# A change to a kernel

A Trainium2 kernel in raw Bass. Each change is traced through the code before it is run; then its result is given, and at the end why.

## The inputs

From the reference program:

~~~python
D_MODEL = 1024
BATCH = 1
SEQ = 256
DEPTH = 1
HEAD_DIM = 64
SCALE = HEAD_DIM ** -0.5
NEG_INF = -1e30
EPS = 1e-6
A_GROUPS = ((128, 1), (512, 4), (2048, 16))
A_HEADS_PER_GROUP = 4
A_HEADS = A_HEADS_PER_GROUP * len(A_GROUPS)
A_WIDTH = A_HEADS * HEAD_DIM
A_OUT = A_HEADS_PER_GROUP * HEAD_DIM
A_BLOCK = max(w // d for w, d in A_GROUPS)
LRU_WIDTH = D_MODEL // 2
LRU_BLOCKS = 8
LRU_BLOCK_DIM = LRU_WIDTH // LRU_BLOCKS
CONV_WIDTH = 4
LRU_C = 8.0
C_HEADS = 8
C_WIDTH = C_HEADS * HEAD_DIM
MOBA_BLOCK = 256
MOBA_TOPK = 3
MOBA_Q_CHUNK = 32
REL_BUCKETS = 32
REL_MAX_DIST = 2048
REL_HEADS = A_HEADS + C_HEADS
FFN_HIDDEN = -(-8 * D_MODEL // (3 * 256)) * 256
IN_SIZES = (A_WIDTH, A_WIDTH, A_WIDTH, LRU_WIDTH, LRU_WIDTH, C_WIDTH, C_WIDTH, C_WIDTH, 3 * D_MODEL)
IN_COLS = sum(IN_SIZES)
DEPTH_2 = 2
ROPE_THETA = 10000.0
Q_BLOCK = 128
A_HEADS_2 = 8
A_KV_HEADS = 2
A_WINDOW = 128
B_HEADS = 4
IDX_HEADS = 4
IDX_DIM = 64
IDX_TOPK_MAX = 256
C_HEADS_2 = 4
C_NOPE = 64
def setup_inputs(seed=0):
    out = dict(first_inputs(seed))
    for name, value in second_inputs(seed + 1).items():
        if name != "x":
            out[name + "_2"] = value
    return out
def setup_inputs(seed=0):
    import zlib
    import numpy as np
    out = dict(_drawn_inputs(seed))
    spreads = {}
    factors = {'lru_ba': 8.0,
     'lru_bx': 6.514,
     'attn_sinks_2': 5.63,
     'c_q_norm_g_2': 4.216,
     'c_kv_norm_g_2': 8.0}
    for name, (base, spread) in spreads.items():
        noise = np.random.default_rng([zlib.crc32(name.encode()), seed]).standard_normal(out[name].shape)
        drawn = base * np.exp(spread * noise) if base else spread * noise
        out[name] = jnp.asarray(drawn.astype(out[name].dtype))
    for name, factor in factors.items():
        out[name] = (out[name] * factor).astype(out[name].dtype)
    return out
~~~

## The kernel

This version passes the check below. Parts that the changes do not touch are left out, as marked.

~~~python
import math
from contextlib import ExitStack
import numpy as np
import concourse.bass as bass
from concourse import mybir
F32 = mybir.dt.float32
F32R = mybir.dt.float32r
ALU = mybir.AluOpType
ACT = mybir.ActivationFunctionType
AX = mybir.AxisListType
P = 128
S = 256
TT = S // P
D = 1024
KD = D // P
NEG = -1e30
SEL = -3e38
HD = 64
A_HEADS, A_GROUPS, A_PER = 12, 3, 4
C_HEADS = 8
# ... lines 21 to 33 left out
IDX_TOPK = 64
C2_SCALE = 96 ** -0.5
ALPHA = (2 * LAYERS) ** 0.25
EPS_LN = 1e-5
# ... lines 38 to 46 stand in the diff
T_L = T_FFN + 3 * FFN_E
L_TILES = 54
PARTS = {("A", 0): 2, ("B", 0): 2, ("D", 0): 2}
def parts_of(kind, e):
# ... lines 51 to 75 left out
def moe_order():
    order, turned, paired, pair_in = [], {}, {}, {}
# ... lines 78 to 80 left out
        order.extend((kind, e, part) for part in range(parts_of(kind, e)))
# ... lines 82 to 126 left out
                add(i % RAW, 4 if kind == "P" else 2, pair_at, pair_tile(l, kind, e, part))
            else:
                add(i % RAW, 1 if kind == "D" else 2, at, moe_tile(l, kind, e, part))
# ... lines 130 to 144 left out
L_SINGLES = [(7, 512, 0), (9, 768, 1)]
# ... lines 146 to 203 left out
    def __init__(self, eng, sem, base=0, per=0, turn=0):
        self.eng, self.sem, self.base, self.per, self.turn, self.n = eng, sem, base, per, turn, 0
# ... lines 206 to 214 left out
def build(nc, I, out):
    with ExitStack() as ctx:
        def sb(name, shape, dt=F32):
            return ctx.enter_context(nc.sbuf_tensor(name, shape, dt))
        def sem(name):
            return ctx.enter_context(nc.semaphore(name))
        ps = ctx.enter_context(nc.psum_tensor("ps", [P, 8, 512], F32))
        def banks(a, b):
            return ps[:, a:b, :].rearrange("p a b -> p (a b)")
        raw = sb("raw", [P, 3, TW])
        whi = sb("whi", [P, 3, TW], F32R)
        wlo = sb("wlo", [P, 3, TW], F32R)
        act_both = sb("act_both", [P, KD, 2, S], F32R)
        act_hi, act_lo = act_both[:, :, 0, :], act_both[:, :, 1, :]
        mix_hi = sb("mix_hi", [P, 10, S], F32R)
        mix_lo = sb("mix_lo", [P, 10, S], F32R)
# ... lines 231 to 238 left out
        with nc.sbuf_tensor("arena", [P, arena_w], F32) as arena:
            pass
        moe_r = sb("moe_r", [P, arena_w], F32R)
        ident = cst[:, C_ID:C_ID + P]
        def carve(at, *shape):
            n = int(np.prod(shape))
            assert at + n <= arena_w
            v = arena[:, at:at + n]
            if len(shape) == 2:
                return v.rearrange("p (a b) -> p a b", a=shape[0])
            if len(shape) == 3:
                return v.rearrange("p (a b c) -> p a b c", a=shape[0], b=shape[1])
            return v
        R1, R2, R3 = 0, 30 * 256, 50 * 256
        qa = carve(R1, 6, S)
# ... lines 254 to 266 stand in the diff
        xbp = carve(R3, LC, LP)
        lru_th = gelu_t
        gb = carve(R3 + 1040, LC, S)
        xc = carve(R3 + 2064, LC, S)
        rr = carve(R3 + 3088, LC, S)
        ig = carve(R3 + 4112, LC, S)
        xn1 = carve(R3 + 16, TT, D)
        diag = carve(R3 + 16 + 2048, TT, P)
        g_rows = carve(R3 + 16 + 2048 + TT * P, P)[0:KD, :]
# ... lines 276 to 390 left out
        g_rows2 = sb("g_rows2", [2 * KD, P])
        squares = sb("squares", [P, 2 * TT])
        ext = pt[0:20, 0:512]
        gt_sb = pt[0:16, 0:S]
# ... lines 395 to 401 stand in the diff
        tr_full, tr_hi, tr_lo = sem("tr_full"), sem("tr_hi"), sem("tr_lo")
        var_ready, rstd_ready = sem("var_ready"), sem("rstd_ready")
        x_in, c_in, init_in, prm_in, lru_in, gln_in = ([sem("x_in0"), sem("x_in1")], sem("c_in"), sem("init_in"), sem("prm_in"),
                                                       sem("lru_in"), sem("gln_in"))
# ... lines 406 to 416 left out
        sc_full, l_ready, p_ready, pt_full, pt_ready, pv_full, o_ready = (
            sem("sc_full"), sem("l_ready"), sem("p_ready"), sem("pt_full"), sem("pt_ready"), sem("pv_full"), sem("o_ready"))
        lam_abs, lam_exp = sem("lam_abs"), sem("lam_exp")
        xc_ready, lru_full, lru_gates, la_ready, a_ready, om_ready, sq_ready, hb_ready, hb_hi, hb_lo = (
            sem("xc_ready"), sem("lru_full"), sem("lru_gates"), sem("la_ready"), sem("a_ready"), sem("om_ready"),
# ... lines 422 to 428 stand in the diff
        tb_full, tb_free, cn_hi, cn_lo = sem("tb_full"), sem("tb_free"), sem("cn_hi"), sem("cn_lo")
        idx_full, idx_relu, mask_ready = sem("idx_full"), sem("idx_relu"), sem("mask_ready")
        cn_var, cn_rstd, cn_ready = sem("cn_var"), sem("cn_rstd"), sem("cn_ready")
        ukv_full, ukv_sb, kcat_ready = sem("ukv_full"), sem("ukv_sb"), sem("kcat_ready")
# ... lines 433 to 442 left out
        g_sig = sem("g_sig")
# ... lines 444 to 459 left out
        def unit_first(u):
            if u < 8:
                i, t = u // 2, 1 - u % 2
                heads = [g * A_PER + i for g in range(A_GROUPS)]
                w = S if t else P
                return dict(t=t, w=w, n=3, low=[x % 2 for x in heads], joint=True, par=u % 2, slot=u % 4, probs=u % 2 * 768, one_bank=False, scale=SCALE,
                            q=[qa[64 * (x % 2):64 * (x % 2) + 64, x // 2, t * P:(t + 1) * P] for x in heads],
                            k=[ka[64 * (x % 2):64 * (x % 2) + 64, x // 2, 0:w] for x in heads],
                            v=[[va[:, kt, x * HD:(x + 1) * HD] for kt in range(w // P)] for x in heads],
                            bias=bias_a[:, :, i, S - w:S], out=o_a[:, t, i * HD:(i + 1) * HD])
            c = u - 8
            t, heads = (1, [2 * c, 2 * c + 1]) if c < 4 else (0, list(range(4 * (c - 4), 4 * (c - 4) + 4)))
            w = S if t else P
            return dict(t=t, w=w, n=len(heads), low=[x % 2 for x in heads], joint=False, par=u % 2, slot=u % 4, probs=u % 2 * 768, one_bank=False, scale=SCALE,
                        q=[qc[64 * (x % 2):64 * (x % 2) + 64, x // 2, t * P:(t + 1) * P] for x in heads],
                        k=[kc[64 * (x % 2):64 * (x % 2) + 64, x // 2, 0:w] for x in heads],
                        v=[[vc[:, kt, x * HD:(x + 1) * HD] for kt in range(w // P)] for x in heads],
                        bias=bias_c[:, heads[0]:heads[-1] + 1, S - w:S],
                        out=o_c[:, t, heads[0] * HD:(heads[-1] + 1) * HD])
# ... lines 479 to 522 left out
        def _(sp):
# ... lines 524 to 530 left out
            def load(c, v, n, src):
                if not isinstance(v, int):
                    apart(sp, hi_made, v * 3 + (c - 2))
                    sp.wait_ge(lo_made, v * 3 + (c - 2))
                else:
                    room(RAW_AT[c + 3 * v])
                d = raw_of(c, v)[:, 0:n]
                if len(src.shape) == 3:
                    d = d.rearrange("p (a b) -> p a b", a=src.shape[1])
                sp.dma_start(d, src).then_inc(raw_in[raw_slot(c + 3 * v) if isinstance(v, int) else c % 3], 16)
            w_in = I["w_in"][0].rearrange("(k p) c -> p k c", p=P)
# ... lines 542 to 548 stand in the diff
            for j in range(2):
                load(T_PC + j, 0, TW, I["p_c"][0].rearrange("(k p) c -> p k c", p=P)[:, :, j * 512:(j + 1) * 512])
            for j in range(4):
                load(T_WO + j, 0, TW, I["w_out"][0].rearrange("(a k p) c -> a p k c", k=2, p=P)[j])
            w_gu = I["w_gu"][0].rearrange("(k p) c -> p k c", p=P)
            w_dn = I["w_down"][0].rearrange("(a k p) c -> a p k c", k=2, p=P)
            load(T_FFN, 0, TW, w_gu[:, :, 0:256])
            load(T_FFN + 1, 0, TW, w_gu[:, :, FFN:FFN + 256])
# ... lines 557 to 567 left out
            def load_gate_up(n, row, k0, kk):
                room(RAW_AT[n])
                for i, w in enumerate(w_gate_up):
                    d = raw_of(n)[:, i * kk * 256:(i + 1) * kk * 256].rearrange("p (k c) -> p k c", k=kk)
                    sp.dma_start(d, w[row][:, k0 // 4, k0 % 4:k0 % 4 + kk, :]).then_inc(raw_in[raw_slot(n)], 16)
            for l in range(LAYERS):
# ... lines 574 to 600 left out
                def gate_up(e, half):
                    kind = "AB"[half]
                    kk = 4 // parts_of(kind, e)
# ... lines 604 to 608 left out
                        load(moe_tile(l, "D", e, part), 0, 2 * c, w_d[row(e)][:, :, part * c:(part + 1) * c])
                def pair_in(x, i):
                    n = pair_tile(l, "P", x, i)
# ... lines 612 to 632 left out
                        pair_tiles("D", MOE_SEQ[p - 2])
# ... lines 634 to 637 left out
            rows = out[0].rearrange("(t p) d -> p t d", p=P)
            sp.wait_ge(tok_ready, 8 * LAYERS - 2)
            sp.dma_start(rows[:, 0, :], x_tok[:, 0, :]).then_inc(out_done, 16)
            for half in range(2):
                cols = slice(half * 512, half * 512 + 512)
                sp.wait_ge(tok_ready, 8 * LAYERS - 1 + half)
                sp.dma_start(rows[:, 1, cols], x_tok[:, 1, cols]).then_inc(out_done, 16)
            sp.wait_ge(out_done, 48)
        @block.gpsimd
        def _(pool):
            link = Chain(pool, pool_seq)
# ... lines 649 to 662 left out
            for i, name in enumerate(("g_ffn", "g_final")):
                src = I[name] if len(I[name].shape) == 2 else I[name].rearrange("(a d) -> a d", a=1)
# ... lines 665 to 668 left out
            for bd, name in ((bd_a, "lru_wa"), (bd_x, "lru_wx")):
                src = I[name][0].rearrange("(c two) d e -> two d c e", two=2)
# ... lines 671 to 676 left out
            rows = bias_dram.ap()
            src = bass.AP(rows.tensor, 0, [[1, P], [2 * S, A_HEADS], [1, S]])
            pool.dma_start(bias_a.rearrange("p g i w -> p (g i) w"), src).then_inc(bias_in, 16)
            src = bass.AP(rows.tensor, A_HEADS * 2 * S, [[1, P], [2 * S, C_HEADS], [1, S]])
# ... lines 681 to 752 left out
        def _(pe):
            link = Chain(pe, pe_seq)
            def tile_ready(c, v=0):
                pe.wait_ge(lo_made, v * 3 + (c + 1))
            def three(o, ah, al, bh, bl, first, last):
                pe.matmul(o, ah, bh, start=first, stop=False)
                pe.matmul(o, ah, bl, start=False, stop=False)
                return pe.matmul(o, al, bh, start=False, stop=last)
            def cols_tile(c, v, bank, n, rows, parts=(0, 1)):
                tile_ready(c, v)
                s = c % 3
                wh = whi[:, s, 0:KD * n].rearrange("p (k c) -> p k c", k=KD)
                wl = wlo[:, s, 0:KD * n].rearrange("p (k c) -> p k c", k=KD)
                for part in parts:
                    m = slice(part * P, (part + 1) * P)
                    for k in range(KD):
                        f, g = k == 0, k == KD - 1
                        if rows:
                            o = ps[:, bank, part * 256:part * 256 + n]
                            last = three(o, act_hi[:, k, m], act_lo[:, k, m], wh[:, k, :], wl[:, k, :], f, g)
                        else:
                            o = ps[:, bank, part * 256:(part + 1) * 256]
                            last = three(o, wh[:, k, m], wl[:, k, m], act_hi[:, k, :], act_lo[:, k, :], f, g)
                if parts[-1] == 1:
                    last.then_inc(tile_used, 1)
            def down_tile(c, v, hi, lo, first, last):
                tile_ready(c, v)
                s = c % 3
                wh = whi[:, s, :].rearrange("p (k c) -> p k c", k=2)
                wl = wlo[:, s, :].rearrange("p (k c) -> p k c", k=2)
# ... lines 783 to 804 left out
            def scores(u, n, lk):
                pe.wait_ge(l_ready, n - 1 if u["one_bank"] else n) if not (isinstance(n, int) and n == 0) else None
                if u["one_bank"]:
                    o = scores_at(u)
                    for j in range(u["n"] // 2):
                        for b in range(2):
                            i = b * (u["n"] // 2) + j
                            x = pe.matmul(o[:, i, :], u["q"][i], u["k"][i], start=True, stop=True)
                    x.then_inc(sc_full, 1)
                    return
                o, low = scores_at(u), None
                for i in sorted(range(u["n"]), key=lambda i: u["low"][i]):
                    if low is not None and u["low"][i] != low:
                        lk(x)
                    low = u["low"][i]
                    x = pe.matmul(o[:, i, :], u["q"][i], u["k"][i], start=True, stop=True)
                x.then_inc(sc_full, 1)
# ... lines 822 to 836 left out
            def values(u, n):
# ... lines 838 to 849 left out
                x.then_inc(pv_full, 1)
# ... lines 851 to 854 left out
            pe.transpose(ps[:, 2, 0:KD], g_rows, ident[0:KD, 0:KD]).then_inc(gmix_full, 1)
# ... lines 856 to 869 left out
            def both_tile(c, v, bank, parts=(0, 1)):
                tile_ready(c, v)
                wh = whi[:, c % 3, :].rearrange("p (k c) -> p k c", k=KD)
                wl = wlo[:, c % 3, :].rearrange("p (k c) -> p k c", k=KD)
# ... lines 874 to 882 left out
                x.then_inc(tile_used, 1)
            def first_tile(c, pairs, apart):
                wh = whi[:, c % 3, :].rearrange("p (k c) -> p k c", k=KD)
                wl = wlo[:, c % 3, :].rearrange("p (k c) -> p k c", k=KD)
# ... lines 887 to 889 left out
                for k in range(KD):
                    if k % 2 == 0:
                        pe.wait_ge(k_hi, pairs + k // 2 + 1)
                    pe.matmul(o, wh[:, k, m], act_hi[:, k, :], start=k == 0, stop=False)
                pe.wait_ge(lo_made, c + 1)
                for k in range(KD):
                    pe.matmul(o, wl[:, k, m], act_hi[:, k, :], start=False, stop=apart and k == KD - 1)
                for k in range(KD):
                    if k % 2 == 0:
                        pe.wait_ge(k_lo, pairs + k // 2 + 1)
                    pe.matmul(ps[:, 0, 256:512] if apart else o, wh[:, k, m], act_lo[:, k, :], start=apart and k == 0, stop=k == KD - 1)
                if apart:
# ... lines 902 to 907 stand in the diff
                    pe.wait_ge(prm_sb, 1)
                if 9 <= s < 17:
                    pe.wait_ge(ring_free, 9)
# ... lines 911 to 928 stand in the diff
                    pe.wait_ge(prm_in, 112)
                    pe.transpose(ps[:, 6, 32:32 + 2 * KD], g_rows2[:, :], ident[0:2 * KD, 0:2 * KD])
                    for c in range(LC):
                        x = pe.transpose(ps[:, 6, c * 8:(c + 1) * 8], prm[:, c * P:(c + 1) * P], ident[0:8, 0:8])
                    x.then_inc(prm_full, 1)
                if 9 <= s < 17:
                    turn_probs(unit_first(s - 9), s - 9)
                if 10 <= s < 18:
                    values(unit_first(s - 10), s - 10)
# ... lines 938 to 949 left out
                if 20 <= s < 26:
                    values(unit_first(8 + s - 20), 8 + s - 20)
                if s == 28:
                    pe.wait_ge(o_ready, 14)
                    pe.wait_ge(pt_ready, 14)
                    for q in range(6):
                        src = o_a[:, :, q * P:(q + 1) * P] if q < 2 else o_c[:, :, (q - 2) * P:(q - 1) * P]
                        for t in range(TT):
# ... lines 958 to 988 stand in the diff
                if t == 0:
                    keep_warm(0, 6, mix_hi[:, 0:2, :])
                pe.wait_ge(diag_set, TT + t + 1)
                turn_scaled(t, False, t == 1)
            def experts(c0, v0, count):
                def gate_up(c, v, e):
                    first = isinstance(e, int) and e == 0
# ... lines 996 to 1014 left out
            for l in range(LAYERS):
                v = l * (L_TILES // 3)
                lk = link
                def half_columns(q, half, t, each=None, rounded=None, remainders=None):
                    w = L_PAIRS[q][1]
                    n = T_L + 3 * v + 2 * q + half
                    wh, wl = (x[:, n % 3, 0:4 * w].rearrange("p (k c) -> p k c", k=4) for x in (whi, wlo))
# ... lines 1022 to 1039 left out
                if l == 0:
# ... lines 1041 to 1044 left out
                    for t in range(TT):
                        for half in range(2):
                            tile_ready(T_L + half)
                            x = half_columns(0, half, t, lambda k: pe.wait_ge(k_lo, 8 + 4 * t + k // 2 + 1))
                            if t:
                                x.then_inc(tile_used, 1)
                        if t == 0:
                            x.then_inc(cols_half, 1)
                else:
                    keep_warm(2, 4)
                    turn(x_tok, 0, l * 8 - 4, first_bank=2)
                    for half in range(2):
                        tile_ready(T_L + half, v)
                        for t in range(TT):
# ... lines 1059 to 1063 left out
                            if half and t == 0:
                                x.then_inc(cols_half, 1)
                        x.then_inc(tile_used, 1)
# ... lines 1067 to 1076 left out
                def pair_columns(q, half, t):
                    if half == 0:
                        pe.wait_ge(ring_free, l * 8 + (N_COL + 2 * q - 1 + t))
                    tile_ready(T_L + 2 * q + half, v)
                    x = half_columns(q, half, t)
                    if half and t == 0:
                        x.then_inc(cols_half, 1)
                    if t == 1:
                        x.then_inc(tile_used, 1)
                def columns(i):
                    j, c0, bank = L_SINGLES[i]
                    pe.wait_ge(ring_free, l * 8 + (N_COL + 5 + i))
                    cols_tile(T_L + j, v, bank, 256, True)
                def up_queries():
# ... lines 1091 to 1094 left out
                    wh = whi[:, s, 0:768].rearrange("p (k c) -> p k c", k=2)
                    wl = wlo[:, s, 0:768].rearrange("p (k c) -> p k c", k=2)
# ... lines 1097 to 1160 left out
                def out_part(j, t, halves=(0, 1)):
                    n = T_L + J_WO + j
                    tile_ready(n, v)
                    wh = whi[:, n % 3, :].rearrange("p (k c) -> p k c", k=2)
                    wl = wlo[:, n % 3, :].rearrange("p (k c) -> p k c", k=2)
# ... lines 1166 to 1175 left out
                def route(t, half, products):
                    n = T_L + J_RT
                    wh = whi[:, n % 3, 0:128].rearrange("p (k c) -> p k c", k=KD)
                    wl = wlo[:, n % 3, 0:128].rearrange("p (k c) -> p k c", k=KD)
# ... lines 1180 to 1265 left out
                def half_hidden(kind, p):
# ... lines 1267 to 1270 left out
                    for part in range(parts):
# ... lines 1272 to 1274 left out
                        wl = wlo[:, n % 3, 0:TW // parts].rearrange("p (two k c) -> p two k c", two=2, k=kk)
                        k0 = (0 if kind == "A" else 4) + part * kk
# ... lines 1277 to 1303 left out
                    n = pair_tile(l, "P", x, i)
# ... lines 1305 to 1341 left out
                def down(p):
# ... lines 1343 to 1345 left out
                    for part in range(parts):
                        n = moe_tile(l, "D", e, part)
# ... lines 1348 to 1350 left out
                        wh = whi[:, n % 3, 0:TW // parts].rearrange("p (c d) -> p c d", c=2)
                        wl = wlo[:, n % 3, 0:TW // parts].rearrange("p (c d) -> p c d", c=2)
# ... lines 1353 to 1371 left out
                def last_down(t, half):
                    n = moe_tile(l, "D", MOE_SEQ[N_RUN - 1])
                    wh = whi[:, n % 3, :].rearrange("p (c d) -> p c d", c=2)
                    wl = wlo[:, n % 3, :].rearrange("p (c d) -> p c d", c=2)
# ... lines 1376 to 1387 left out
                        pair_tiles("D", MOE_SEQ[p - 2])
# ... lines 1389 to 1411 left out
                tile_ready(moe_tile(l, "D", MOE_SEQ[N_RUN - 1]))
# ... lines 1413 to 1418 left out
                last_down(1, 1).then_inc(tile_used, 1)
        @block.scalar
        def _(act):
            link = Chain(act, act_seq)
            def split_hi(c, v=0, n=TW):
# ... lines 1424 to 1427 left out
                if not (isinstance(v, int) and c + 3 * v < 3):
                    act.wait_ge(tile_used, v * 3 + (c - 2))
                act.activation(whi[:, c % 3, 0:n], raw_of(c, v)[:, 0:n], ACT.Copy).then_inc(hi_made, 1)
            def turned_hi(n, dst, first_bank):
                for t in range(TT):
                    for half in range(2):
                        act.wait_ge(tr_full, n * 4 + (2 * t + half + 1))
                        act.activation(dst[:, 4 * half:4 * half + 4, t * P:(t + 1) * P],
                                       ps[:, first_bank + 2 * t + half, :].rearrange("p (k c) -> p k c", k=4), ACT.Copy).then_inc(tr_hi, 1)
# ... lines 1437 to 1450 left out
            def probs_out(u, n):
                act.wait_ge(pt_full, n + 1)
                if not (isinstance(n, int) and n == 0):
                    act.wait_ge(pv_full, n)
                m = u["n"] * u["w"]
                act.activation(pt[:, 0:m], banks(2, 4)[:, 0:m], ACT.Copy).then_inc(pt_ready, 1)
            act.dma_start(ident, I["shape_consts"][:, 0:P]).then_inc(c_in, 16)
# ... lines 1458 to 1475 left out
            def scaled_hi(g0, pairs, m, apart=False):
                for k in range(KD):
                    act.wait_ge(k_full, pairs + k // (4 if apart and m.start else 2) + 1)
                    x = act.activation(act_hi[:, k, m], turned_at(k, m, apart), ACT.Copy, scale=g_col[:, g0 + k:g0 + k + 1])
# ... lines 1480 to 1488 stand in the diff
                elif ct < 6:
                    dst = ka[:, 2 * (ct - 3):2 * (ct - 3) + 2, :]
                elif ct < 9:
                    dst = va[:, :, (ct - 6) * 256:(ct - 5) * 256]
                elif ct < 11:
                    if ct == 9:
                        act.wait_ge(pad_zero, 1)
                        act.wait_ge(k_lo, 4)
                    dst = xbp[:, 2 * (ct - 9):2 * (ct - 9) + 2, 3:3 + S]
                elif ct < 13:
                    dst = gb[:, 2 * (ct - 11):2 * (ct - 11) + 2, :]
                elif ct < 15:
# ... lines 1501 to 1514 stand in the diff
                act.activation(dst, src, ACT.Copy).then_inc(ring_free, 1)
            for s in range(N_COL):
                if 10 <= s < 18:
                    probs_out(unit_first(s - 10), s - 10)
                if 20 <= s < 26:
                    probs_out(unit_first(8 + s - 20), 8 + s - 20)
                if s >= 1:
                    evac(s - 1)
                if s == 4:
# ... lines 1524 to 1526 left out
                    act.activation(ext, ps[0:20, 7, :], ACT.Copy).then_inc(ext_sb, 1)
                if 9 <= s < 17:
                    exps(unit_first(s - 9), s - 9)
                if s == 19:
                    act.wait_ge(lru_full, 1)
                    act.wait_ge(prm_sb, 1)
                    for c in range(LC):
                        x = act.activation(rr[:, c, :], ps[:, 4 + c // 2, (c % 2) * 256:(c % 2) * 256 + 256], ACT.Sigmoid,
                                           bias=prm_t[:, c, 5:5+1])
                    x.then_inc(lru_gates, 1)
                    for c in range(LC):
                        x = act.activation(ig[:, c, :], ps[:, 2 + c // 2, (c % 2) * 256:(c % 2) * 256 + 256], ACT.Sigmoid,
                                           bias=prm_t[:, c, 6:6+1])
                    x.then_inc(lru_gates, 1)
# ... lines 1541 to 1546 stand in the diff
                if s == 26:
                    act.wait_ge(la_ready, 1)
                    act.wait_ge(gelu_done, 1)
                    r2 = rr.rearrange("p a b -> p (a b)")
                    link(act.activation(lru_th, r2, ACT.Tanh, scale=-1.0))
# ... lines 1552 to 1555 left out
                if s == 29:
                    act.wait_ge(ot_full, 1)
                    for b in range(3):
                        a = (0, 6, 8)[b]
                        act.activation(mix_hi[:, a:a + 2, :].rearrange("p a (t q) -> p (a t) q", q=P),
# ... lines 1561 to 1568 stand in the diff
            act.activation(mix_hi[:, 2:6, :], xc, ACT.Copy).then_inc(hb_hi, 1)
            for n in range(T_PA + 2, T_WO):
                split_hi(n)
# ... lines 1572 to 1579 stand in the diff
            split_hi(T_FFN + 1)
            sum_squares(1)
            act.wait_ge(gcol2, 1)
            scaled_hi(KD, 4, slice(0, S))
            def experts(c0, v0, count):
                def silu(e, c, v):
                    act.wait_ge(gate_sum, e + 1)
                    if not (isinstance(e, int) and e == 0):
                        act.wait_ge(t_ready, e)
                    act.activation(f_silu, f_gate, ACT.Silu).then_inc(silu_done, 1)
                def hidden(e, c, v, dst=hid_hi):
                    act.wait_ge(t_ready, e + 1)
                    if c is not None:
                        act.wait_ge(tile_used, v * 3 + (c + 1))
                    act.activation(dst, f_t.rearrange("p (a b) -> p a b", a=2), ACT.Copy).then_inc(hid_h, 1)
# ... lines 1595 to 1615 left out
            for l in range(LAYERS):
# ... lines 1617 to 1629 left out
                def evac_pair(q, t):
                    if t == 0:
                        act.wait_ge(cols_half, l * 3 + q + 1)
                    else:
                        act.wait_ge(tile_used, l * L_TILES + (T_L + 2 * q + 2))
                    c0, w = L_PAIRS[q]
                    dst, src = h[:, t, c0:c0 + w], ps[:, t, 0:w]
                    if c0 < AK:
                        dst = dst.rearrange("p (j b d) -> p b j d", b=2, d=HD)
                        src = src.rearrange("p (b j d) -> p b j d", b=2, d=HD)
                    act.activation(dst, src, ACT.Copy).then_inc(ring_free, 1)
                def evac_single(i):
                    j, c0, bank = L_SINGLES[i]
                    act.wait_ge(tile_used, l * L_TILES + (T_L + j + 1))
                    act.activation(h[:, :, c0:c0 + 256], ps[:, bank, :].rearrange("p (a b) -> p a b", a=2), ACT.Copy).then_inc(ring_free, 1)
                def block_out(b, pieces, bank=2, k=P):
                    act.wait_ge(tb_full, l * 10 + (b + 1))
                    for i, (dst, b0, n) in enumerate(pieces):
                        src = banks(bank, bank + 2)[0:k, b0 * P:(b0 + n) * P].rearrange("p (a b) -> p a b", b=S)
# ... lines 1649 to 1668 left out
                act.wait_ge(pv_full, l * U_PER + U_L0)
# ... lines 1670 to 1751 left out
                    act.wait_ge(pair_used, pair_tile(l, "P", x, 3) + 1)
# ... lines 1753 to 1761 left out
                        act.wait_ge(tile_used, moe_used(l, "D", 4 * g + 7))
# ... lines 1763 to 1796 left out
        def _(dve):
            link = Chain(dve, dve_seq)
# ... lines 1799 to 1833 left out
            def outs(u, n, lk):
# ... lines 1835 to 1841 left out
                src = pv_at(u).rearrange("p (n e) -> p n e", e=HD)
                r = spread(rden[:, slot, 0:m], 2, HD)
                if u["one_bank"]:
                    src, r = (x.rearrange("p (b j) e -> p b j e", b=2) for x in (src, r))
                dve.tensor_tensor(o, src, r, ALU.mult).then_inc(o_ready, 1)
            link(dve.memset(pt[:, 0:512], 1.0))
            dve.tensor_copy(mix_hi[:, 8:10, :].rearrange("p a b -> p (a b)"), pt[:, 0:512]).then_inc(warm_rows, 1)
            for t in range(TT):
                dve.wait_ge(sq_sum, t + 1)
                dve.tensor_scalar(var[:, t:t + 1], squares[:, t:t + 1], 1.0 / D, EPS_RMS, ALU.mult, ALU.add).then_inc(var_ready, 1)
# ... lines 1852 to 1854 left out
            for t in range(TT):
                dve.wait_ge(rstd_ready, t + 1)
                dve.tensor_scalar(diag[:, t, :], ident, rstd[:, t:t + 1], None, ALU.mult).then_inc(diag_set, 1)
# ... lines 1858 to 1867 left out
            for s in range(N_COL):
# ... lines 1869 to 1903 left out
                if 13 <= s < 13 + LC:
                    c = s - 13
                    dve.wait_ge(ring_free, 11)
# ... lines 1907 to 1914 left out
                if s == 25:
                    dve.wait_ge(lru_gates, 2)
# ... lines 1917 to 1927 left out
                if s == 29:
# ... lines 1929 to 1934 left out
                    for b in range(3):
                        a = (0, 6, 8)[b]
                        dve.wait_ge(ot_hi, b + 1)
                        dve.tensor_tensor(mix_lo[:, a:a + 2, :].rearrange("p a (t q) -> p (a t) q", q=P),
                                          backward(ps[:, (2, 3, 6)[b], :].rearrange("p (a q) -> p a q", q=P)),
                                          mix_hi[:, a:a + 2, :].bitcast(F32).rearrange("p a (t q) -> p (a t) q", q=P),
                                          ALU.subtract).then_inc(ot_lo, 1)
            dve.wait_ge(gelu_done, 1)
            dve.tensor_tensor(xc, xc, gb, ALU.mult).then_inc(hb_ready, 1)
# ... lines 1944 to 1972 stand in the diff
                def add(t, half):
                    dve.wait_ge(*((tile_used, used) if t and half else (early_out, 3 * nth - 2 + 2 * t + half)))
                    x = x_tok[:, t, half_of(half)]
                    dve.tensor_tensor(x, x, ps[:, 4 + 2 * t + half, :], ALU.add).then_inc(x_added, 1)
                def mean_square(t):
                    dve.wait_ge(sq_sum, 4 * nth - 2 + 2 * t + 2)
                    link(dve.tensor_tensor(var[:, t:t + 1], squares[:, 2 * t:2 * t + 1], squares[:, 2 * t + 1:2 * t + 2], ALU.add))
                    dve.tensor_scalar(var[:, t:t + 1], var[:, t:t + 1], 1.0 / D, EPS_RMS, ALU.mult, ALU.add).then_inc(var_ready, 1)
                def diagonal(t):
                    dve.wait_ge(rstd_ready, 2 * nth + t + 1)
                    dve.tensor_scalar(diag2[:, t, :], ident, rstd[:, t:t + 1], None, ALU.mult).then_inc(diag_set, 1)
# ... lines 1984 to 2002 left out
            def experts(c0, v0, count):
# ... lines 2004 to 2006 left out
                def gate(e, c, v):
                    dve.wait_ge(tile_used, v * 3 + (c + 1))
# ... lines 2009 to 2011 left out
                def product(e, c, v):
                    dve.wait_ge(tile_used, v * 3 + (c + 1))
# ... lines 2014 to 2021 left out
                def hidden(e, hi=hid_hi, lo=hid_lo):
                    dve.wait_ge(hid_h, e + 1)
                    dve.tensor_tensor(lo, f_t.rearrange("p (a b) -> p a b", a=2), hi.bitcast(F32), ALU.subtract).then_inc(hid_l, 1)
# ... lines 2025 to 2053 left out
            def layer(l, last):
# ... lines 2055 to 2100 left out
                def strike_out(r):
                    for o, w in ((0, S), (S, P)):
                        src = score if r == 0 else pick
# ... lines 2104 to 2282 left out
                            dve.wait_ge(tile_used, moe_used(l, "D", MOE_SEQ[p]))
# ... lines 2284 to 2327 left out
                        dve.wait_ge(tile_used, moe_used(l, "D", MOE_SEQ[N_RUN - 1]))
# ... lines 2329 to 2373 left out
~~~

## The check

Each version is built for the chip and then run in the instruction-level simulator with its race detector on. The run must end, and the outputs must be finite and agree with the reference within bounds. A version can fail by a data race, a semaphore race, a deadlock, NaN or inf, wrong values, a read of memory that it has not written, or a refusal by the build. The simulator fills memory that was never written with NaN and refuses most reads of bytes that still belong to an earlier tile.

## Change 1, to the kernel above

~~~diff
--- before.py
+++ after.py
@@ -38,9 +38,14 @@
 C_QR, C_KVR = 256, 128
 AQ, AK, AV, BQ, BK, BV, IQ, IK, IW, CQ, CKV, CKR = 0, 512, 640, 768, 1024, 1088, 1152, 1408, 1472, 1476, 1732, 1860
 TW = 2048
-COL_TILES = [0, 3, 6, 1, 4, 7, 2, 5, 8] + list(range(9, 31))
+def both_halves(tile):
+    return [(tile, 0), (tile, 1)]
+COL_TILES = [0, 3, 1, 4] + both_halves(6) + [2, 5, 8] + list(range(9, 16)) + both_halves(17) + [16]
+GATE_PAIRS = 6
+COL_TILES += [x for p in range(GATE_PAIRS) for x in both_halves(19 + 2 * p)]
 N_COL = len(COL_TILES)
-G_LATE = 28
+HALVES_DONE = [n for n, x in enumerate(COL_TILES) if isinstance(x, tuple) and x[1]]
+G_NOW = GATE_PAIRS - 1
 T_PA, T_PB, T_PC, T_WO = 31, 32, 34, 36
 T_FFN = 40
 FFN_E = FFN // 256
@@ -254,13 +259,13 @@
         ka = carve(R1 + 1536, 6, S)
         va = carve(R1 + 3072, TT, A_HEADS * HD)
         bias_a = carve(R1 + 4608, A_GROUPS, A_PER, S)
-        gates = carve(R1, 24, S)
+        gates = carve(R1, TT, 3 * D)
         gelu_t = carve(R1 + 6144, LC * S)
         bias_c = carve(R2, C_HEADS, S)
         qc = carve(R2 + 2048, 4, S)
         kc = carve(R2 + 3072, 4, S)
         vc = carve(R2 + 4096, TT, C_HEADS * HD)
-        merged = carve(R2, KD, S)
+        merged = carve(R2, TT, D)
         diag2 = carve(R2 + 2048, TT, P)
         squared = [carve(at, 512) for at in (R2 + 2304, R2 + 2816, R2 + 3328, R1 + 1536)]
         LP = S + 4
@@ -395,7 +400,7 @@
         bias_dram = nc.dram_tensor("bias_rows", (20, 2 * S), F32, kind="Internal")
         raw_in = [sem(f"raw_in{i}") for i in range(RAW)]
         hi_made, lo_made, tile_used = sem("hi_made"), sem("lo_made"), sem("tile_used")
-        ring_free, cols_half = sem("ring_free"), sem("cols_half")
+        ring_free, cols_half, first_rows = sem("ring_free"), sem("cols_half"), sem("first_rows")
         p_read = sem("p_read")
         lay_in, c2_in = sem("lay_in"), sem("c2_in")
         tok_ready = sem("tok_ready")
@@ -422,7 +427,7 @@
             sem("sq_ready"), sem("hb_ready"), sem("hb_hi"), sem("hb_lo"))
         gelu_in, gelu_tanh, gelu_done, rden_b1 = sem("gelu_in"), sem("gelu_tanh"), sem("gelu_done"), sem("rden_b1")
         ot_full, ot_hi, ot_lo = sem("ot_full"), sem("ot_hi"), sem("ot_lo")
-        m_ready, m_hi, m_lo = sem("m_ready"), sem("m_hi"), sem("m_lo")
+        m_ready, merged_turned, m_hi, m_lo = sem("m_ready"), sem("merged_turned"), sem("m_hi"), sem("m_lo")
         g_full, u_full, silu_done, t_ready, hid_h, hid_l = (
             sem("g_full"), sem("u_full"), sem("silu_done"), sem("t_ready"), sem("hid_h"), sem("hid_l"))
         rope_done = sem("rope_done")
@@ -542,7 +547,10 @@
             for t in range(TT):
                 sp.dma_start(x_tok[:, t, :], I["x"][0, t * P:(t + 1) * P, :]).then_inc(x_in[t], 16)
             for n, tile in enumerate(COL_TILES):
-                load(n, 0, TW, w_in[:, :, tile * 256:(tile + 1) * 256])
+                if isinstance(tile, tuple):
+                    load(n, 0, TW, w_in[:, 4 * tile[1]:4 * tile[1] + 4, tile[0] * 256:tile[0] * 256 + 512])
+                else:
+                    load(n, 0, TW, w_in[:, :, tile * 256:(tile + 1) * 256])
             load(T_PA, 0, TW, I["p_a"][0].rearrange("(k p) c -> p k c", p=P))
             for j in range(2):
                 load(T_PB + j, 0, TW, I["p_b"][0].rearrange("(k p) c -> p k c", p=P)[:, :, j * 512:(j + 1) * 512])
@@ -902,6 +910,18 @@
                     both_tile(c, 0, 0, (1,))
                 else:
                     cols_tile(c, 0, 0, 256, False, (1,))
+            def rows_half(s, t):
+                half = COL_TILES[s][1]
+                wh = whi[:, s % 3, :].rearrange("p (k c) -> p k c", k=4)
+                wl = wlo[:, s % 3, :].rearrange("p (k c) -> p k c", k=4)
+                m = slice(t * P, (t + 1) * P)
+                for i in range(4):
+                    k = 4 * half + i
+                    x = three(ps[:, (s - half + t) % 2, :], act_hi[:, k, m], act_lo[:, k, m], wh[:, i, :], wl[:, i, :], k == 0, k == KD - 1)
+                if half and t == 0:
+                    x.then_inc(first_rows, 1)
+                if t:
+                    x.then_inc(tile_used, 1)
             for s in range(N_COL):
                 if s == 9:
                     pe.wait_ge(ext_sb, 1)
@@ -911,18 +931,22 @@
                     scores(unit_first(s - 9), s - 9, link)
                 if 20 <= s < 25:
                     scores(unit_first(8 + s - 19), 8 + s - 19, link)
-                if s >= 2:
+                paired = isinstance(COL_TILES[s], tuple)
+                if s >= 2 and not (paired and COL_TILES[s][1]):
                     pe.wait_ge(ring_free, s - 1)
-                rows = COL_TILES[s] in (6, 7, 8, 17, 18)
                 if s == 0:
                     first_tile(0, 0, False)
-                elif s == 19:
-                    cols_tile(s, 0, s % 2, 256, rows, (0,))
-                    pe.wait_ge(lru_gates, 2)
-                    scores(unit_first(8), 8, link)
-                    cols_tile(s, 0, s % 2, 256, rows, (1,))
+                elif paired:
+                    tile_ready(s)
+                    rows_half(s, 0)
+                    if COL_TILES[s][1] == 0:
+                        pe.wait_ge(ring_free, s)
+                    if s == 19:
+                        pe.wait_ge(lru_gates, 2)
+                        scores(unit_first(8), 8, link)
+                    rows_half(s, 1)
                 else:
-                    cols_tile(s, 0, s % 2, 256, rows)
+                    cols_tile(s, 0, s % 2, 256, COL_TILES[s] == 8)
                 if s == 2:
                     pe.wait_ge(init_in, 48)
                     pe.matmul(ps[0:20, 7, :], tabx[:, :], buck, start=True, stop=True).then_inc(ext_full, 1)
@@ -958,31 +982,45 @@
                             b = 2 * q + t
                             x = pe.transpose(ps[:, (2, 3, 6)[b // 4], (b % 4) * P:(b % 4 + 1) * P], src[:, t, :], ident)
                     x.then_inc(ot_full, 1)
-            def project(c, banks_, kk, k0, last_bank=None):
-                tile_ready(c)
-                w = TW // kk
+            def project(c, bank, kk, k0, t):
                 wh = whi[:, c % 3, :].rearrange("p (k c) -> p k c", k=kk)
                 wl = wlo[:, c % 3, :].rearrange("p (k c) -> p k c", k=kk)
-                order = range(w // P) if last_bank is None else list(range(2, w // P)) + [0, 1]
-                for ct in order:
-                    if last_bank is not None and ct == 0:
-                        pe.wait_ge(ring_free, last_bank)
-                    o = ps[:, banks_[ct // 2], (ct % 2) * 256:(ct % 2) * 256 + 256]
-                    m = slice(ct * P, (ct + 1) * P)
+                m = slice(t * P, (t + 1) * P)
+                for b in range(4 // kk):
+                    d = slice(b * 512, b * 512 + 512)
                     for k in range(kk):
-                        x = three(o, wh[:, k, m], wl[:, k, m], mix_hi[:, k0 + k, :], mix_lo[:, k0 + k, :], k == 0, k == kk - 1)
-                x.then_inc(tile_used, 1)
+                        x = three(ps[:, bank + b, :], mix_hi[:, k0 + k, m], mix_lo[:, k0 + k, m], wh[:, k, d], wl[:, k, d],
+                                  k == 0, k == kk - 1)
+                return x
+            def turn_merged(half):
+                pe.wait_ge(m_ready, half + 1)
+                for i in range(4):
+                    for t in range(TT):
+                        x = pe.transpose(ps[:, 2 * half + i // 2, (i % 2) * S + t * P:(i % 2) * S + (t + 1) * P],
+                                         merged[:, t, (4 * half + i) * P:(4 * half + i + 1) * P], ident)
+                x.then_inc(merged_turned, 1)
             pe.wait_ge(ring_free, N_COL - 1)
             pe.wait_ge(ot_lo, 3)
-            project(T_PA, (0, 1, 2, 3), 2, 0, N_COL)
+            tile_ready(T_PA)
+            project(T_PA, 2, 2, 0, 1)
+            pe.wait_ge(ring_free, N_COL)
+            project(T_PA, 0, 2, 0, 0).then_inc(tile_used, 1)
             pe.wait_ge(hb_lo, 1)
-            project(T_PB, (4, 5), 4, 2)
-            project(T_PB + 1, (6, 7), 4, 2)
+            for j in range(2):
+                tile_ready(T_PB + j)
+                project(T_PB + j, 4 + 2 * j, 4, 2, 0)
+                project(T_PB + j, 5 + 2 * j, 4, 2, 1).then_inc(tile_used, 1)
             pe.wait_ge(p_read, 1)
-            project(T_PC, (0, 1), 4, 6)
-            project(T_PC + 1, (2, 3), 4, 6)
+            for j in range(2):
+                tile_ready(T_PC + j)
+                project(T_PC + j, 2 * j, 4, 6, 0)
+                if j == 1:
+                    turn_merged(0)
+                project(T_PC + j, 2 * j + 1, 4, 6, 1).then_inc(tile_used, 1)
             pe.wait_ge(p_read, 3)
             for j in range(4):
+                if j == 1:
+                    turn_merged(1)
                 pe.wait_ge(m_lo, j // 2 + 1)
                 down_tile(T_WO + j, 0, act_hi[:, 2 * j:2 * j + 2, :], act_lo[:, 2 * j:2 * j + 2, :], j == 0, j == 3)
             for t in range(TT):
@@ -1480,9 +1518,29 @@
                     if k % 2:
                         x.then_inc(k_hi, 1)
             split_hi(1)
+            def evac_rows(s, t):
+                ct = COL_TILES[s][0]
+                if t:
+                    act.wait_ge(tile_used, s + 1)
+                else:
+                    act.wait_ge(first_rows, HALVES_DONE.index(s) + 1)
+                if ct == 6:
+                    dst = va[:, t, 0:512]
+                elif ct == 17:
+                    dst = vc[:, t, :]
+                else:
+                    if ct == 19 and t == 0:
+                        act.wait_ge(pv_full, 8)
+                    c = (ct - 19) * 256
+                    dst = gates[:, t, c:c + 512]
+                act.activation(dst, ps[:, (s - 1 + t) % 2, :], ACT.Sigmoid if ct == 19 + 2 * G_NOW else ACT.Copy).then_inc(ring_free, 1)
             def evac(s):
+                ct = COL_TILES[s]
+                if isinstance(ct, tuple):
+                    if ct[1]:
+                        evac_rows(s, 1)
+                    return
                 act.wait_ge(tile_used, s + 1)
-                ct = COL_TILES[s]
                 src = ps[:, s % 2, :].rearrange("p (a b) -> p a b", a=2)
                 if ct < 3:
                     dst = qa[:, 2 * ct:2 * ct + 2, :]
@@ -1501,14 +1559,6 @@
                     dst = qc[:, 2 * (ct - 13):2 * (ct - 13) + 2, :]
                 elif ct < 17:
                     dst = kc[:, 2 * (ct - 15):2 * (ct - 15) + 2, :]
-                elif ct < 19:
-                    dst = vc[:, :, (ct - 17) * 256:(ct - 16) * 256]
-                else:
-                    if ct == 19:
-                        act.wait_ge(pv_full, 8)
-                    act.activation(gates[:, 2 * (ct - 19):2 * (ct - 19) + 2, :], src, ACT.Copy if s < G_LATE else ACT.Sigmoid)\
-                        .then_inc(ring_free, 1)
-                    return
                 if ct < 3 or 13 <= ct < 15:
                     dst = dst.rearrange("p a (t q) -> p (a t) q", q=P)
                     src = backward(src.rearrange("p a (t q) -> p (a t) q", q=P))
@@ -1541,6 +1591,8 @@
                 if 19 <= s < 25:
                     exps(unit_first(8 + s - 19), 8 + s - 19)
                 split_hi(s + 2)
+                if s in HALVES_DONE:
+                    evac_rows(s, 0)
                 if s == 24:
                     act.wait_ge(gelu_in, 1)
                     act.activation(gelu_t, gelu_t, ACT.Tanh, scale=0.7978845608028654).then_inc(gelu_tanh, 1)
@@ -1561,8 +1613,7 @@
                                        backward(ps[:, (2, 3, 6)[b], :].rearrange("p (a q) -> p a q", q=P)), ACT.Copy)\
                             .then_inc(ot_hi, 1)
                 if s in (29, 30):
-                    a, b = ((0, 8), (8, 2 * (G_LATE - 19)))[s - 29]
-                    g = gates[:, a:b, :].rearrange("p a b -> p (a b)")
+                    g = gates[:, s - 29, 0:G_NOW * 512]
                     act.activation(g, g, ACT.Sigmoid).then_inc(g_sig, 1)
             evac(N_COL - 1)
             act.wait_ge(hb_ready, 1)
@@ -1572,8 +1623,9 @@
             split_hi(T_WO)
             split_hi(T_WO + 1)
             for j in range(2):
-                act.wait_ge(m_ready, j + 1)
-                act.activation(act_hi[:, 4 * j:4 * j + 4, :], merged[:, 4 * j:4 * j + 4, :], ACT.Copy).then_inc(m_hi, 1)
+                act.wait_ge(merged_turned, j + 1)
+                act.activation(act_hi[:, 4 * j:4 * j + 4, :], banks(2 * j, 2 * j + 2).rearrange("p (k s) -> p k s", s=S), ACT.Copy)\
+                    .then_inc(m_hi, 1)
             split_hi(T_WO + 2)
             split_hi(T_WO + 3)
             split_hi(T_FFN)
@@ -1944,29 +1996,29 @@
             dve.wait_ge(hb_hi, 1)
             dve.tensor_tensor(mix_lo[:, 2:6, :], xc, mix_hi[:, 2:6, :].bitcast(F32), ALU.subtract).then_inc(hb_lo, 1)
             split_lo(T_PA + 2)
-            tmp = carve(R3, KD // 2, S)
+            tmp = carve(R3, TT, 512)
             dve.wait_ge(tile_used, T_PA + 1)
             dve.wait_ge(g_sig, 2)
             dve.wait_ge(ring_free, N_COL)
-            dve.tensor_tensor(merged, banks(0, 4).rearrange("p (a b) -> p a b", b=S), gates[:, 0:8, :], ALU.mult)\
+            dve.tensor_tensor(merged, banks(0, 4).rearrange("p (t d) -> p t d", t=TT), gates[:, :, 0:D], ALU.mult)\
                 .then_inc(p_read, 1)
             dve.wait_ge(p_read, 1)
             for i, (c, b0) in enumerate(((T_PB, 4), (T_PB + 1, 6), (T_PC, 0), (T_PC + 1, 2))):
                 split_lo(T_PB + 2 + i)
                 dve.wait_ge(tile_used, c + 1)
                 half = i % 2
-                g = gates[:, 8 + 4 * i:12 + 4 * i, :]
-                dve.tensor_tensor(tmp, banks(b0, b0 + 2).rearrange("p (a b) -> p a b", b=S), g, ALU.mult).then_inc(p_read, 1)
+                g = gates[:, :, D + 512 * i:D + 512 * i + 512]
+                dve.tensor_tensor(tmp, banks(b0, b0 + 2).rearrange("p (t d) -> p t d", t=TT), g, ALU.mult).then_inc(p_read, 1)
                 dve.wait_ge(p_read, i + 2)
-                m = merged[:, 4 * half:4 * half + 4, :]
+                m = merged[:, :, 512 * half:512 * half + 512]
                 ins = dve.tensor_tensor(m, m, tmp, ALU.add)
                 if i < 2:
                     link(ins)
                 else:
                     ins.then_inc(m_ready, 1)
                     dve.wait_ge(m_hi, half + 1)
-                    dve.tensor_tensor(act_lo[:, 4 * half:4 * half + 4, :], m, act_hi[:, 4 * half:4 * half + 4, :].bitcast(F32),
-                                      ALU.subtract).then_inc(m_lo, 1)
+                    dve.tensor_tensor(act_lo[:, 4 * half:4 * half + 4, :], banks(2 * half, 2 * half + 2).rearrange("p (k s) -> p k s", s=S),
+                                      act_hi[:, 4 * half:4 * half + 4, :].bitcast(F32), ALU.subtract).then_inc(m_lo, 1)
             for n in range(T_WO + 2, T_FFN + 2):
                 split_lo(n)
             def add_and_factor(used, nth):
~~~

### Trace

1. Hunks in order.
- H1: `COL_TILES` gains paired entries; `HALVES_DONE`, `G_NOW` = 5; `G_LATE` goes.
- H2: `gates` becomes [TT, 3072] at R1, `merged` [TT, 1024] at R2, same word counts.
- H3, H4: semaphores `first_rows`, `merged_turned`.
- H5: a paired load takes 4 k-chunks by 512 columns.
- H6, H7: `rows_half` into banks 0/1; new `ring_free` waits; `scores(unit_first(8))` sits between the two row halves of s=19.
- H8: `project` in row form; `turn_merged` transposes `merged` into banks 0 to 3.
- H9 to H12: `evac_rows`, its calls, the late sigmoid over `gates[:, s-29, 0:2560]`.
- H13, H14: `act_hi`, `act_lo` now come from banks 0 to 3; gate products in row form.

2. The list. s0..3 = 0,3,1,4; s4,5 = (6,0),(6,1); s6..8 = 2,5,8; s9..15 = 9..15; s16,17 = (17,·); s18 = 16; s19..30 = pairs 19,21,..,29. `N_COL` = 31, equal to `T_PA`. `HALVES_DONE` = 5,17,20,22,24,26,28,30. Pair 6 covers tiles 6 and 7, so `va[:, t, 0:512]`, and tile 8 fills 512:768. Each load is 4×512 = 2048 = `TW`, one DMA as before.

3. Does `ring_free` keep its count? A pair at (s, s+1) increments twice: t0 in ACT iteration s+1, t1 in iteration s+2 through `evac(s+1)`. The total stays 31. PE writes bank `(s-half+t)%2`; ACT reads `(s-1+t)%2` at the second half's s: the same bank.
- s=4: t0 bank 0 after `ring_free` ≥3 (evac 2, bank 0); t1 bank 1 after ≥4 (evac 3).
- s=6: bank 0 after ≥5, the t0 evacuation; s=7: bank 1 after ≥6, the t1 evacuation.
- s=19: t0 bank 1 after ≥18 (pair 16, t1, bank 1); t1 bank 0 after ≥19 (evac 18, bank 0).
- s=29: t0 bank 1 after ≥28, t1 bank 0 after ≥29; evacuations 30 and 31.
The t0 read runs beside PE writes to the other bank. Each group owns its bank, with start only at k=0. The ring is sound.

4. Operands of the units. `ring_free` ≥9 covers s≤8: all of `qa`, `ka`, `va`. `scores(unit_first(8))` at s=19 follows ≥19, so `kc` tile 16 (s=18) and `vc` (counts 17, 18) are in. DVE's `ring_free, 11` still means `xbp`. `gates` row 0 now spans `qa` and `ka`, row 1 `va` and `bias_a`; the first write waits `pv_full` 8, after all A units, and the rest follow it on ACT.

5. A cycle around `evac_rows(s, 0)`? ACT iteration 20 waits `first_rows` 3, which needs PE past s=19 and s=20's scores. PE s=19 needs `ring_free` 19 (ACT iteration 19 start), `lru_gates` 2 (iteration 19), tile 20 (split in iteration 18). The scores at s=20 need `l_ready` 9, which follows unit 8's scores, issued before `rows_half(19, 1)`. ACT's `exps` of unit 9 in iteration 20 needs only those scores. At s=5 PE needs `ring_free` 4, from iteration 4. No cycle appears in the printed lines.

6. The sigmoid. At s=29 row 0, columns 0:2560, were written up to iteration 28 (pair 27, t0). At s=30 row 1's last write was `evac(28)` in iteration 29. Pair 29 gets Sigmoid directly into 2560:3072, since 19+2·5 = 29. Every column is treated once. Are these same-engine read-after-writes ordered? The writes increment `ring_free` 28 and 29. In iteration 29 ACT has waited `tile_used` 29, which does not imply count 28. `split_hi(31)` waits `tile_used` 29 too. `ot_full` 1 comes from the end of PE s=28, which last waited `ring_free` 26 and 27 at s=27. The waits at lines 1552 to 1555 are left out. So the printed waits reach count 27 only, while the write of columns 2048:2560, row 0, is count 28.

7. Testing step 6 against the old code. Before, s=29 read `gates[0:8]`, written at counts 20 to 23, covered by PE's earlier waits. At s=30 it read tiles up to s=27, count 28; `evac(29)` waited `tile_used` 30, and PE s=29 had waited `ring_free` 28. So the old code ordered both reads through PE. Now at s=30, `evac(29)` returns at once, but `split_hi(32)` waits `tile_used` 30, and PE s=29 waited `ring_free` 29 before `rows_half(29, 1)`: closed. For s=29, the question is whether anything ACT waits on follows count 28. `ot_full`: PE at s=28 waits `o_ready` 14 and `pt_ready` 14, both from iteration 25's units, earlier than count 28. `tile_used` 29 is `rows_half(28, 1)`, which as a second half has no ring wait. No printed wait carries count 28 to the sigmoid at s=29. The Trainium skill page "VectorE: DVE Perf Modes" states that the compiler treats a same-engine read-after-write as needing a semaphore. The sigmoid reads and rewrites `gates[:, 0, 2048:2560]` with only queue order behind the Copy of iteration 28. That is an unordered pair.

8. Projections. `project(T_PA, 2, ·, t=1)` fills banks 2, 3 after `ot_lo` 3; t=0 fills banks 0, 1 after `ring_free` 31. `banks(0,4)` as (t d) matches. P_B uses banks 4+2j+t, matching (t d) with 512 columns. P_C j=0 writes banks 0, 1 after `p_read` 1.

9. `turn_merged(0)` writes banks 0, 1 after `m_ready` 1, which follows DVE's `p_read` 4, the read of those banks. DVE i=2 needs `split_lo(T_PC+2)` and `tile_used` 35, both available. Then `m_hi` 1 needs ACT past `split_hi(T_WO+1)`, which waits `tile_used` 35 only, on the printed lines. No cycle. ACT reads banks 0, 1, then DVE after `m_hi`, so they do not overlap. `turn_merged(1)` writes banks 2, 3 after `m_ready` 2; j=0's `down_tile` precedes it and needs only `m_lo` 1. The bank layout (k s) matches `i // 2`, `(i % 2) * S + t * P`. The subtraction has one PSUM input, which is legal. The banks of `down_tile` and of the later turn are in left-out lines.

10. Weighing. Shapes, counts and PSUM use close, and no deadlock shows. One fault stands: the in-place sigmoid at s=29 over `gates[:, 0, 0:2560]` is not ordered after the Copy at `ring_free` count 28, where the old code had such an order through PE. Lines 1552 to 1555 lie between the two and are left out; on the printed lines a data race on ScalarE is forecast.

Verdict before the run: it fails with a data race (chance of passing: 35 in 100).

### Result

The version failed with a data race.

~~~text
RaceCondition: Single-core race (core 0)
READ(arena) without proper synchronization with prior op WRITE(arena) which is Activation instruction #122, but this READ is only synchronized with Activation instructions through #120.
Prior Instruction I-7182 : ACT Activation wait:S[first_rows]>=7 out=[dt.float32@arena_set+2048:[[17936, 128], [1, 512]]] in=[dt.float32@ps_set+512:[[4096, 128], [1, 512]], 0, 1, 0] func=ActivationFunctionType.Copy  update:S[ring_free]++1
Current Instruction I-7194 : ACT Activation out=[dt.float32@arena_set:[[17936, 128], [1, 2560]]] in=[dt.float32@arena_set:[[17936, 128], [1, 2560]], 0, 1, 0] func=ActivationFunctionType.Sigmoid  update:S[g_sig]++1
~~~

## Trying a fix

Steps 6 and 7 found this fault. Instruction #122, I-7182, is the `evac_rows(28, 0)` Copy into words 2048:2560 of `arena`, `ring_free` 28; I-7194 is the s=29 Sigmoid over words 0:2560, ordered only through #120. A wait for that count on ACT closes it.

~~~diff
--- before.py
+++ after.py
@@ -1614,4 +1614,5 @@
                             .then_inc(ot_hi, 1)
                 if s in (29, 30):
+                    act.wait_ge(ring_free, s - 1)
                     g = gates[:, s - 29, 0:G_NOW * 512]
                     act.activation(g, g, ACT.Sigmoid).then_inc(g_sig, 1)
~~~

At s=29 the wait is for 28, row 0's last Copy; at s=30 it is for 29, row 1's last Copy, where PE already carried that order. Both increments stand earlier in ACT's stream, so no deadlock arises, and later increments follow the counted ones. The pair written at counts 30 and 31 uses other columns. A second fault in the projections or in left-out lines remains the main risk. Chance of passing: 85 in 100.

The patched version passed the check.

The run confirms that the printed line closes the reported pair and that nothing behind it fails in the simulator; the patched version was not run on a chip. It cures the fault with a real completion wait, and the whole change stays. At s=29 it still lets the Copy of count 29 be in flight. The wait at s=30 repeats an order that PE already carried, so the run does not show that it is needed.

## Why change 1 failed

The rule comes from the message: a ScalarE read must be ordered by a wait or an explicit drain after an earlier ScalarE write of the same bytes, and queue order does not count.

Before the change the s=29 sigmoid stayed four tiles wide and well behind the copies, and PE's `ring_free` wait on every trip carried the order to ScalarE through `tile_used`. Now it spans columns 0:2560 of row 0, the last of them written at `ring_free` count 28 in iteration 28, while the waits reach count 27 only.

Harm on a chip is not settled. The Trainium skill page "VectorE: DVE Perf Modes" reports stale same-engine reads between consecutive ops, removed by one intervening DVE op. Here five printed ScalarE copies stand between the write and the read, and this was not run on a chip.

The trace in hindsight. Steps 6 and 7 decided it: they placed the Copy at `ring_free` count 28 and showed that the printed waits reach count 27 only. One detail of step 5 is false: PE's s=19 needs tile 19, split in iteration 17, while tile 20 is first needed at s=20. The step's finding of no cycle is unaffected.

The result settles the doubt of steps 6 and 10: the left-out ScalarE lines between the Copy and the sigmoid carry no such order. The patched version differs by one wait, issued at s=29 and s=30, so the findings of steps 3, 4, 8 and 9 on the ring, the operands, the projections and the transposes, and the absence of a deadlock in step 5, hold in the simulator.

Resting on left-out lines: step 5's `l_ready`, step 7's timing of `o_ready` 14, and step 9's "waits `tile_used` 35 only", since part of `split_hi` is not printed.

To carry over. When a change widens or moves a ScalarE pass over bytes that ScalarE wrote earlier, find the semaphore count of the last write to those bytes and check that some wait before the pass reaches that count, directly or through another engine. Recount it when the PE ring waits that carried the order are skipped on some trips.
